# A change to a kernel

A Trainium2 kernel in raw Bass. Each change is traced through the code before it is run; then its result is given, and at the end why.

## The inputs

From the reference program:

~~~python
D_MODEL = 1024
BATCH = 1
SEQ = 512
DEPTH = 1
EPS = 1e-6
CONV_CH = 512
CONV_K = 31
N_HEADS = 8
HEAD_DIM = 64
ATT_W = N_HEADS * HEAD_DIM
N_IDX_HEADS = 4
IDX_DIM = 64
TOPK_MAX = 256
Q_BLOCK = 128
NUM_BUCKETS = 32
MAX_DISTANCE = 128
SSM_HEADS = 8
SSM_HEAD_DIM = 64
SSM_INNER = SSM_HEADS * SSM_HEAD_DIM
SSM_GROUPS = 2
SSM_STATE = 128
SSM_CONV_K = 4
SSM_XBC = SSM_INNER + 2 * SSM_GROUPS * SSM_STATE
CHUNK = 128
D_MIX = CONV_CH + ATT_W + SSM_INNER
COL_SIZES = [CONV_CH, CONV_CH,
             ATT_W, ATT_W, ATT_W,
             N_IDX_HEADS * IDX_DIM, IDX_DIM, N_IDX_HEADS,
             SSM_INNER, SSM_XBC, SSM_HEADS]
SPLITS = [int(v) for v in np.cumsum(COL_SIZES)[:-1]]
D_IN = int(sum(COL_SIZES))
D_FF = 2816
FFN_CONV_K = 3
kernel_name = "hybrid_conv_dsa_ssd_block"
_drawn_inputs = setup_inputs
def setup_inputs(seed: int = 0) -> dict:
    key = jax.random.key(seed)
    ks = jax.random.split(key, 24)
    f32 = jnp.float32
    nrm = lambda k, shape, scale: jax.random.normal(k, shape, f32) * scale
    gain = lambda k, shape: 1.0 + 0.05 * jax.random.normal(k, shape, f32)
    dt0 = jnp.exp(jax.random.uniform(ks[14], (DEPTH, SSM_HEADS), f32, math.log(1e-3), math.log(1e-1)))
    return {
        "x": jax.random.normal(ks[0], (BATCH, SEQ, D_MODEL), f32),
        "rel_bias": nrm(ks[1], (NUM_BUCKETS, N_HEADS), 0.1),
        "norm_mix_g": gain(ks[2], (DEPTH, D_MODEL)),
        "w_in": nrm(ks[3], (DEPTH, D_MODEL, D_IN), D_MODEL ** -0.5),
        "conv_dw_w": nrm(ks[4], (DEPTH, CONV_K, CONV_CH), CONV_K ** -0.5),
        "conv_dw_b": nrm(ks[5], (DEPTH, CONV_CH), 0.02),
        "conv_ln_g": gain(ks[6], (DEPTH, CONV_CH)),
        "conv_ln_b": nrm(ks[7], (DEPTH, CONV_CH), 0.02),
        "q_norm_g": gain(ks[8], (DEPTH, HEAD_DIM)),
        "k_norm_g": gain(ks[9], (DEPTH, HEAD_DIM)),
        "ssm_conv_w": nrm(ks[10], (DEPTH, SSM_CONV_K, SSM_XBC), SSM_CONV_K ** -0.5),
        "ssm_conv_b": nrm(ks[11], (DEPTH, SSM_XBC), 0.02),
        "dt_bias": dt0 + jnp.log(-jnp.expm1(-dt0)),
        "a_log": jnp.log(jax.random.uniform(ks[12], (DEPTH, SSM_HEADS), f32, 1.0, 16.0)),
        "d_skip": gain(ks[13], (DEPTH, SSM_HEADS)),
        "ssm_norm_g": gain(ks[15], (DEPTH, SSM_INNER)),
        "w_out": nrm(ks[16], (DEPTH, D_MIX, D_MODEL), D_MIX ** -0.5),
        "norm_ffn_g": gain(ks[17], (DEPTH, D_MODEL)),
        "w_up": nrm(ks[18], (DEPTH, D_MODEL, 2 * D_FF), D_MODEL ** -0.5),
        "ffn_conv_w": nrm(ks[19], (DEPTH, FFN_CONV_K, 2 * D_FF), FFN_CONV_K ** -0.5),
        "ffn_conv_b": nrm(ks[20], (DEPTH, 2 * D_FF), 0.02),
        "w_down": nrm(ks[21], (DEPTH, D_FF, D_MODEL), D_FF ** -0.5),
    }
def setup_inputs(seed=0):
    import zlib
    import numpy as np
    out = dict(_drawn_inputs(seed))
    spreads = {}
    factors = {'rel_bias': 7.377,
     'conv_dw_b': 4.379,
     'conv_ln_g': 2.891,
     'conv_ln_b': 8.0,
     'q_norm_g': 8.0,
     'k_norm_g': 8.0,
     'ssm_conv_b': 3.871,
     'd_skip': 4.747,
     'ffn_conv_b': 4.471}
    for name, (base, spread) in spreads.items():
        noise = np.random.default_rng([zlib.crc32(name.encode()), seed]).standard_normal(out[name].shape)
        drawn = base * np.exp(spread * noise) if base else spread * noise
        out[name] = __import__('jax').numpy.asarray(drawn.astype(out[name].dtype))
    for name, factor in factors.items():
        out[name] = (out[name] * factor).astype(out[name].dtype)
    return out
~~~

## The kernel

This version passes the check below. Parts that the changes do not touch are left out, as marked.

~~~python
from contextlib import ExitStack
import numpy as np
import concourse.bass as bass
from concourse import mybir
ALU = mybir.AluOpType
ACT = mybir.ActivationFunctionType
AX_X = mybir.AxisListType.X
F32 = mybir.dt.float32
F32R = mybir.dt.float32r
BF16 = mybir.dt.bfloat16
P = 128
SEQ, DM = 512, 1024
NT = SEQ // P
KD = DM // P
EPS = 1e-6
CONV_CH, CONV_K = 512, 31
NH, HD = 8, 64
NIH, ID = 4, 64
TOPK = 128
NBUCKET, MAXDIST = 32, 128
SH, SP_, SG, SK = 8, 64, 2, 4
D_FF, FK = 2816, 3
NF = D_FF // P
COLS = np.cumsum([0, CONV_CH, CONV_CH, 512, 512, 512, NIH * ID, ID, NIH, 512, 1024, SH])
C_CA, C_CG, C_Q, C_K, C_V, C_IQ, C_IK, C_IW, C_Z, C_XBC, C_DT = [int(v) for v in COLS[:-1]]
MASKED = -3.0e38
TAKEN = -3.3e38
NG = 640
R_CB, R_LG, R_LB, R_SW, R_SB, R_FB = 0, 4, 8, 12, 44, 52
R_QG, R_KG = 96, 97
N_ROW0 = 98
R_CW = N_ROW0
R_FW = R_CW + CONV_K * 4
N_PRM = R_FW + FK * 2 * NF
MIX_TILE = {"att": 4, "conv": 0, "ssm": 8}
CHUNKS = [("iq", 0)]
for what in "qkv":
# ... lines 38 to 44 left out
NSLOT = 2
def bucket_onehot():
    n = np.maximum(511 - np.arange(NG), 0)
    nf = np.maximum(n, 1).astype(np.float32)
    half = NBUCKET // 2
    large = half + (np.log(nf / np.float32(half)) / np.float32(np.log(MAXDIST / half))
                    * np.float32(NBUCKET - half)).astype(np.int32)
    b = np.where(n < half, n, np.minimum(large, NBUCKET - 1))
    return (np.arange(NBUCKET)[:, None] == b[None, :]).astype(np.float32)
TOP_SLOTS = (9, 34)
DW_SLOTS = (38, 49, 69)
SSD_SLOTS = (67, 71, 76, 80)
DW_POOL = 1
POOL_COLS = 640
POOL_LO = [c for c in range(UP0) if CHUNKS[c] not in (("k", 1), ("v", 1))]
def make_plan():
    slots = [[("mg", n // 4, n % 4)] for n in range(4 * UP0)]
    front = [[] for _ in slots]
    def put(n, *steps):
        slots[n] += steps
    fill = [[] for _ in slots]
# ... lines 66 to 68 left out
    def spread(steps, a, b):
        for i, st_ in enumerate(steps):
            fill[a + i * (b - a + 1) // len(steps)].append(st_)
    at = {c: 4 * n for n, c in enumerate(CHUNKS[:UP0])}
# ... lines 73 to 80 left out
    spread(rounds, *TOP_SLOTS)
    put(TOP_SLOTS[1] + 1, ("sel",))
    put(1, ("gtab",))
    for h in range(NH):
        put(11 + h, ("tbias", h))
    for w, what in enumerate("qk"):
        n = at[(what, 1)]
        for t in range(NT):
# ... lines 89 to 125 left out
        put(n, ("xbase", m))
        put(n + 1, *[("xtap", m, i) for i in range(1, SK)])
    s0 = at[("z", 0)] + 2
    put(s0, ("silux",), ("cs",))
    put(s0 + 1, *[("xt", t) for t in range(NT)])
    for t in range(NT):
        put(at[("z", 1)] + 1 + t, ("ev", "z", t))
    put(at[("z", 1)] + 5, ("siluz",))
    for t, n in enumerate(SSD_SLOTS):
        put(n, ("csr", t))
        front[n + 1].append(("seg", t))
        put(n + 1, ("ssd", t))
        front[n + 2].append(("sct", t))
# ... lines 139 to 161 left out
PLAN = [("norm", t) for t in range(NT)] + [("hi", 0), ("lo", 0)]
PLAN += [("wsplit",), ("prm",)] + make_plan()
def make_groups():
    acc, aux, out, step = [], [], [], {}
    n = n_out = 0
    def group(*key):
        nonlocal n
        acc.append(key)
        n += 1
        step[key] = n
    for s in PLAN:
        k = s[0]
        if k in ("prm", "tbias", "idx", "score", "turn", "ln", "lnT", "qkT", "cs", "iwT",
                 "yT"):
            aux.append(s)
        elif k in ("norm", "h2"):
# ... lines 178 to 186 left out
            step[("pv", s[2])] = n_out
        elif k == "xt":
            aux.append(("xs", s[1]))
        elif k == "csr":
            aux += [("csr", s[1], 0), ("csr", s[1], 1)]
        elif k == "ssd":
            aux.append(("gt2", s[1]))
            if s[1] < NT - 1:
# ... lines 195 to 230 left out
HIGH = []
# ... lines 232 to 234 left out
    elif s[0] in ("attout", "ssdT"):
# ... lines 236 to 239 left out
FFN_BANK = [(len(ACC) + i) % 4 for i in range(4)]
ROUND0 = [(len(ACC) + i) // 4 for i in range(4)]
RING = {}
# ... lines 243 to 245 left out
DOWN_BANK = [7, 4, 5, 6] + FFN_BANK
DRAINS = [(len(ACC) + 3 - b) // 4 for b in range(4)]
DRAINS += [sum(RING[g][2] == b for g in AUX) for b in (4, 5, 6)] + [len(OUT)]
def build(nc, x, rel_bias, norm_mix_g, w_in, conv_dw_w, conv_dw_b, conv_ln_g, conv_ln_b, q_norm_g,
          k_norm_g, ssm_conv_w, ssm_conv_b, dt_bias, a_log, d_skip, ssm_norm_g, w_out, norm_ffn_g,
          w_up, ffn_conv_w, ffn_conv_b, w_down, onehot, out):
    x, out = x[0], out[0]
    w_in, w_out, w_up, w_down = w_in[0], w_out[0], w_up[0], w_down[0]
    gdram = nc.dram_tensor("distance_table", (NH, NG), F32, kind="Internal").ap()
    with ExitStack() as ctx:
        base = (nc.sbuf_base + 63) // 64 * 64
        top = [base]
        def at(name, shape, dt, offset=None):
            size = (int(np.prod(shape[1:])) * (2 if dt == BF16 else 4) + 31) // 32 * 32
            if offset is None:
                offset = top[0]
                top[0] += size
            return nc.alloc_sbuf_tensor_at(name, shape, dt, offset=offset)
        def region(kb):
            o = top[0]
            top[0] += int(kb * 1024)
            return o
        K = 1024
        ident = at("ident", [P, P], F32)
        tri = at("tri", [P, P], F32)
        neg_l = at("neg_l", [P, P], F32)
        neg_q = at("neg_q", [P, P], F32)
        ones = at("ones", [P, P], F32)
        prm = at("prm", [P, N_PRM], F32)
# ... lines 275 to 282 left out
        r1, r3, r4, r5, r6, r7, rs = (region(kb) for kb in (16, 16, 16, 10.5, 16, 16, 8))
# ... lines 284 to 289 left out
        ws_lo = at("small_lo", [P, KD, ID + 12], F32R, r4 + 9216)
        oneh = at("onehot_sb", [NBUCKET, NG], F32, r7)
        relb = at("relb", [NBUCKET, NH], F32, r7 + 2560)
        gsb = at("gsb", [NH, NG], F32, r7 + 3 * K)
        jrev = at("jrev", [P, P], F32, r7 + 6 * K)
        trev = at("trev", [P, NH, 512], F32, r6)
        tbias = at("tbias", [P, NH, 512], F32, r2)
        iqT = at("iqT", [P, 2, SEQ], F32, r3)
        ikT = at("ikT", [P, SEQ], F32, r3 + 4 * K)
        iwT = at("iwdtT", [P, SEQ], F32, rs + 2 * K)
# ... lines 300 to 319 left out
        xd = at("xd", [P, 512], F32, r5 + 4 * K)
        xdd = at("xdd", [P, 512], F32, r5 + 6 * K)
        yb = at("yb", [P, 512], F32, r5 + 8 * K)
        xskip = at("xskip", [P, 512], F32)[:, :]
        tapped = [dump, xskip]
        gssm = at("gssm", [P, 512], F32)
        dec = at("dec", [P, SH, P], F32, rs)
        sct = at("sct", [P, SH, P], F32, rs + 4 * K)
        ssm_hi = at("ssm_hi", [P, 4, SEQ], F32R, r4)
        ssm_lo = at("ssm_lo", [P, 4, SEQ], F32R, r4 + 8 * K)
        u_in = at("u_in", [P, 4, SEQ], F32, r7)
# ... lines 331 to 345 left out
        MIX = {"att": (att_hi, att_lo), "conv": (conv_hi, conv_lo), "ssm": (ssm_hi, ssm_lo)}
        free = [0]
        def col(n):
            free[0] += n
            return st[:, free[0] - n:free[0]]
# ... lines 351 to 355 left out
        dtx, dte, dtu, dtl, dtv, dta = (col(32) for _ in range(6))
# ... lines 357 to 359 left out
        csx, ecs = col(96), col(96)
# ... lines 361 to 367 left out
        bank = [ctx.enter_context(nc.psum_tensor(f"bank{b}", [P, 512], F32)) for b in range(8)]
        def sem(name):
            return ctx.enter_context(nc.semaphore(name))
        s_x = [sem(f"x_landed{t}") for t in range(NT)]
        s_const, s_rows, s_small, s_hbc, s_oneh = (
            sem(n) for n in ("consts_made", "rows_landed", "small_landed",
                             "head_params_landed", "onehot_landed"))
        s_gout, s_trev, s_x2, s_yout, s_gm, s_gf = (
            sem(n) for n in ("gtable_stored", "trev_landed", "x2_landed", "y_stored",
                             "gm_row_landed", "gf_row_landed"))
        w_landed = [sem(f"w_landed{n}") for n in range(NSLOT)]
        w_hi_ready, w_lo_ready = sem("w_hi_ready"), sem("w_lo_ready")
        pool_lo_ready = sem("pool_lo_ready")
        ws_hi_ready, ws_lo_ready = sem("ws_hi_ready"), sem("ws_lo_ready")
        acc_step, aux_done, out_done = sem("acc_step"), sem("aux_done"), sem("out_done")
# ... lines 383 to 386 left out
        xn_ready = sem("xn_ready")
# ... lines 388 to 398 left out
        xbase_ready, xtap_ready, xbc_ready = sem("xbase_ready"), sem("xtap_ready"), sem("xbc_ready")
        z_ready = sem("z_ready")
        csx_ready, ecs_ready = sem("csx_ready"), sem("ecs_ready")
        seg_ready, dec_ready, sct_ready = sem("seg_ready"), sem("dec_ready"), sem("sct_ready")
        xd_ready = sem("xd_ready")
        yg_ready, yss_ready, yms_ready, yrs_ready, yn_ready = (
            sem(n) for n in ("yg_ready", "yss_ready", "yms_ready", "yrs_ready", "yn_ready"))
# ... lines 406 to 415 left out
        def ps(*key):
            return bank[RING[key][2]]
        def finished(eng, *key):
            ring, n = RING[key][:2]
            if ring in ("acc", "out"):
                eng.wait_ge(acc_step if ring == "acc" else out_done, STEP[key])
            else:
                eng.wait_ge(aux_done, n + 1)
        def evacuated(eng, *key):
            eng.wait_ge(drained[RING[key][2]], RING[key][3] + 1)
        def drain(ins, *key):
            ins.then_inc(drained[RING[key][2]], 1)
        def claim(eng, *key):
            if RING[key][3]:
                eng.wait_ge(drained[RING[key][2]], RING[key][3])
# ... lines 431 to 443 left out
        def part_lo(eng, c, ready):
            cols = slice(0, POOL_COLS) if ready is pool_lo_ready else \
                slice(POOL_COLS if c in POOL_LO else 0, 2048)
            eng.wait_ge(w_hi_ready, c + 1)
            slot = c % NSLOT
            eng.tensor_tensor(wlo[:, slot, cols], wraw[:, slot, cols],
                              whi[:, slot, cols].bitcast(F32), ALU.subtract).then_inc(ready, 1)
        @block.sync
        def _(sp):
            def load(c):
                what, i = CHUNKS[c]
                if c >= NSLOT:
                    sp.wait_ge(w_lo_ready, c - NSLOT + 1)
                    if c - NSLOT in POOL_LO:
                        sp.wait_ge(pool_lo_ready, POOL_LO.index(c - NSLOT) + 1)
                slot = wraw[:, c % NSLOT, :]
                done = w_landed[c % NSLOT]
                if what in ("iq", "xbc"):
                    c0 = C_IQ if what == "iq" else C_XBC + 256 * i
                    src = w_in[:, c0:c0 + 256].rearrange("(k p) n -> p k n", p=P)
                    dst = slot.rearrange("p (k n) -> p k n", k=KD)
                    for a in (0, 4):
                        sp.dma_start(dst[:, a:a + 4], src[:, a:a + 4]).then_inc(done, 16)
                elif what in ("conv", "up"):
                    w, ca, cg = (w_in, C_CA, C_CG) if what == "conv" else (w_up, 0, D_FF)
                    dst = slot.rearrange("p (k s n) -> p k s n", k=KD, s=2)
                    for s, c0 in enumerate((cg, ca)):
                        src = w[:, c0 + P * i:c0 + P * i + P].rearrange("(k p) n -> p k n", p=P)
                        sp.dma_start(dst[:, :, s], src).then_inc(done, 16)
                elif what == "down":
                    dst = slot.rearrange("p (k n) -> p k n", k=2)
                    for k in range(2):
                        r = P * (2 * i + k)
                        sp.dma_start(dst[:, k], w_down[r:r + P, :]).then_inc(done, 16)
                else:
                    if what == "out":
                        src = w_out[P * MIX_TILE[i[0]]:P * (MIX_TILE[i[0]] + 4),
                                    512 * i[1]:512 * i[1] + 512]
                    else:
                        c0 = {"q": C_Q, "k": C_K, "v": C_V, "z": C_Z}[what]
                        src = w_in[512 * i:512 * i + 512, c0:c0 + 512]
                    src = src.rearrange("(k p) n -> p k n", p=P)
                    dst = slot.rearrange("p (k n) -> p k n", k=4)
                    for a in (0, 2):
                        sp.dma_start(dst[:, a:a + 2], src[:, a:a + 2]).then_inc(done, 16)
            def put_rows(r, v):
                sp.dma_start(rows[r % P:r % P + v.shape[0], r // P, :], v).then_inc(s_rows, 16)
            def vec(v):
                return v.rearrange("o (r c) -> (o r) c", c=P)
# ... lines 493 to 518 left out
            for s in PLAN:
                if s[0] == "lo" and s[1] + NSLOT < UP0 + 2:
                    load(s[1] + NSLOT)
                elif s[0] == "gtab":
                    evacuated(sp, "gt", 0)
                    evacuated(sp, "gt", 1)
                    sp.dma_start(gdram, gsb[:, :]).then_inc(s_gout, 16)
                    sp.wait_ge(s_gout, 16)
                    finished(sp, "hT", NT - 1, 1)
                    src = bass.AP(gdram.tensor, 0, [[1, P], [NG, NH], [1, 512]])
                    sp.dma_start(trev[:, :, :], src).then_inc(s_trev, 16)
                elif s == ("xt", 0):
                    sp.wait_ge(tm_ready, NT * NH)
                    for t in range(NT):
                        sp.dma_start(x2[:, t, :], x[P * t:P * t + P, :]).then_inc(s_x2, 16)
                elif s == ("ssdT", NT - 1):
                    evacuated(sp, "yT", NT - 1)
                    sp.dma_start(gf_row[:, :], norm_ffn_g.to_broadcast([P, DM])).then_inc(s_gf, 16)
            with sp.Fori(0, NF // 2 - 1) as n:
                for s in range(2):
# ... lines 539 to 554 left out
        def _(pool):
            n_link = [0]
            def link(ins):
                n_link[0] += 1
                ins.then_inc(pool_step, 1)
                pool.wait_ge(pool_step, n_link[0])
# ... lines 561 to 565 left out
            link(pool.affine_select(out=tri[:, :], in_=ones[:, :], compare_op=ALU.is_ge, fill=0.0,
                                    base=0, pattern=[[1, P]], channel_multiplier=-1))
            link(pool.memset(neg_l[:, :], 0.0))
            link(pool.memset(jrev[:, :], 0.0))
            link(pool.affine_select(out=neg_q[:, :], in_=neg_l[:, :], compare_op=ALU.is_ge,
                                    fill=MASKED, base=0, pattern=[[-1, P]], channel_multiplier=1))
            link(pool.affine_select(out=neg_l[:, :], in_=neg_l[:, :], compare_op=ALU.is_ge,
                                    fill=MASKED, base=0, pattern=[[1, P]], channel_multiplier=-1))
            pool.affine_select(out=jrev[:, :], in_=jrev[:, :], compare_op=ALU.not_equal, fill=1.0,
                               base=-(P - 1), pattern=[[1, P]], channel_multiplier=1)\
                .then_inc(s_const, 1)
            def inverse_root(out_, in_, ready):
                n = out_.free_size()
                pool.tensor_tensor(out_, in_, half_neg[:, 0:n], ALU.pow).then_inc(ready, 1)
            for s in PLAN:
# ... lines 581 to 590 left out
                elif k == "score":
                    _, i, b, h = s
                    W = P * (b + 1)
                    if i == 0:
                        finished(pool, "qkT", "k", 3)
                        for hh in range(NH):
                            evacuated(pool, "tbias", hh)
                    if i >= 2:
                        evacuated(pool, "score", i - 2, *divmod(i - 2, NH))
                    if b:
# ... lines 601 to 632 left out
                    def per_head(ap):
                        return ap.unsqueeze(2).to_broadcast([P, SH, SP_])
# ... lines 635 to 652 left out
        def _(act):
            n_link = [0]
            def link(ins):
                n_link[0] += 1
                ins.then_inc(act_step, 1)
                act.wait_ge(act_step, n_link[0])
            def high(out_, in_):
                act.activation(out_, in_, ACT.Copy).then_inc(hi_evac, 1)
            def take(dst, *key):
                finished(act, *key)
                drain(act.activation(dst, ps(*key)[:, :], ACT.Copy), *key)
            def split_hi(c):
                act.wait_ge(w_landed[c % NSLOT], 32 * (c // NSLOT + 1))
                if c >= NSLOT:
                    act.wait_ge(acc_step, STEP[("chunk", c - NSLOT)])
                act.activation(whi[:, c % NSLOT, :], wraw[:, c % NSLOT, :], ACT.Copy)\
                    .then_inc(w_hi_ready, 1)
            act.dma_start(gm_row[:, :], norm_mix_g.to_broadcast([P, DM])).then_inc(s_gm, 16)
            act.wait_ge(s_const, 1)
            act.activation(warm[:, 0:1], half_neg[:, 0:1], ACT.Square)
            def norm_hi(dst, key, t):
                for g in range(2):
                    finished(act, key, t, g)
                    high(dst[:, 4 * g:4 * g + 4, P * t:P * t + P],
                         ps(key, t, g)[:, :].rearrange("p (k q) -> p k q", k=4))
            for s in PLAN:
                k = s[0]
                if k == "prm":
                    finished(act, "prm")
                    drain(act.activation(prm[:, :], ps("prm")[:, 0:N_PRM], ACT.Copy), "prm")
                elif k == "gtab":
                    for i in range(2):
                        finished(act, "gt", i)
                        n = 512 if i == 0 else NG - 512
                        drain(act.activation(gsb[:, 512 * i:512 * i + n], ps("gt", i)[0:NH, 0:n],
                                             ACT.Copy), "gt", i)
                elif k == "norm":
                    t = s[1]
                    act.wait_ge(s_x[t], 16)
                    act.activation(xn[:, t, :], x_sb[:, t, :], ACT.Square,
# ... lines 693 to 695 left out
                elif k == "wsplit":
                    norm_hi(hhi, "hT", NT - 1)
                    act.wait_ge(s_small, 48)
                    act.activation(ws_hi[:, :, :], ws_raw[:, :, :], ACT.Copy).then_inc(ws_hi_ready, 1)
                elif k == "ev":
                    _, what, i = s
# ... lines 702 to 707 left out
                                             ACT.Copy), "ik", 0)
                        continue
                    dst = {"iq": iqT, "v": v_tok, "z": z_tok, "cg": u_acc, "ca": u_in}.get(what)
                    take(dst[:, i, :], what, i)
                elif k == "glu":
                    j = s[1]
                    evacuated(act, "cg", j)
# ... lines 715 to 723 left out
                elif k == "hi":
                    split_hi(s[1])
                elif k == "tbias":
                    finished(act, *s)
                    drain(act.activation(tbias[:, s[1], :], ps(*s)[:, :], ACT.Copy), *s)
                elif k == "idx":
                    _, b, h = s
                    i = (b - 1) * NIH + h
                    W = P * (b + 1)
# ... lines 733 to 781 left out
                elif k == "evT":
# ... lines 783 to 788 left out
                    W = P * (b + 1)
# ... lines 790 to 794 left out
                         ps("pv", b)[:, :].rearrange("p (j q) -> p j q", j=4))
# ... lines 796 to 799 left out
                elif k == "cs":
                    act.wait_ge(csx_ready, 1)
                    act.activation(ecs, csx, ACT.Exp).then_inc(ecs_ready, 1)
                elif k == "seg":
                    t = s[1]
                    for g in range(SG):
                        act.wait_ge(seg_ready, SG * t + g + 1)
                        d = dec[:, 4 * g:4 * g + 4, :]
                        act.activation(d, d, ACT.Exp).then_inc(dec_ready, 1)
                elif k == "ssd":
                    t = s[1]
# ... lines 811 to 882 left out
        def _(dve):
            n_link = [0]
            def link(ins):
                n_link[0] += 1
                ins.then_inc(dve_step, 1)
                dve.wait_ge(dve_step, n_link[0])
            def wait_high(key):
                dve.wait_ge(hi_evac, HIGH.index(key) + 1)
            def norm_lo(key, t):
                for g in range(2):
                    dve.wait_ge(hi_evac, HIGH.index((key, t, g)) + 1)
                    c = (slice(None), slice(4 * g, 4 * g + 4), slice(P * t, P * t + P))
                    drain(dve.tensor_tensor(hlo[c], ps(key, t, g)[:, :]
                                            .rearrange("p (k q) -> p k q", k=4),
                                            hhi[c].bitcast(F32), ALU.subtract), key, t, g)
            for s in PLAN:
# ... lines 899 to 919 left out
                    drain(dve.tensor_copy(iwdt, ps("iwT")[:, 0:12 * NT]
                                          .rearrange("p (t c) -> p t c", c=12)), "iwT")
# ... lines 922 to 960 left out
                elif k == "idx":
                    _, b, h = s
                    i = (b - 1) * NIH + h
                    W = P * (b + 1)
# ... lines 965 to 987 left out
                elif k == "sel":
                    for b in (1, 2, 3):
                        W = P * (b + 1)
# ... lines 991 to 1016 left out
                elif k == "score":
                    _, i, b, h = s
                    W = P * (b + 1)
# ... lines 1020 to 1035 left out
                                            ps("pv", b)[:, :].rearrange("p (j q) -> p j q", j=4),
# ... lines 1037 to 1049 left out
                        drain(ins, "xbc", m)
                elif k == "cs":
                    finished(dve, "cs")
                    drain(dve.tensor_copy(csx[:, 0:64], ps("cs")[:, 0:64]), "cs")
                    evacuated(dve, "cs")
                    dve.tensor_tensor(csx[:, 64:96], csx[:, 32:64], csx[:, 0:32], ALU.subtract)\
                        .then_inc(csx_ready, 1)
                elif k == "seg":
                    t = s[1]
                    for g in range(SG):
                        d = dec[:, 4 * g:4 * g + 4, :]
                        finished(dve, "csr", t, g)
                        dve.wait_ge(csx_ready, 1)
                        if t:
                            evacuated(dve, "gt2", t - 1)
                        c = SH * t + 4 * g
                        drain(dve.tensor_tensor(
                            d, ps("csr", t, g)[:, :].rearrange("p (h l) -> p h l", h=4),
                            csx[:, c:c + 4].unsqueeze(2).to_broadcast([P, 4, P]), ALU.subtract),
                            "csr", t, g)
                        evacuated(dve, "csr", t, g)
                        dve.tensor_tensor(d, d, neg_l[:, :].unsqueeze(1).to_broadcast([P, 4, P]),
                                          ALU.add).then_inc(seg_ready, 1)
                elif k == "sct":
                    t = s[1]
                    if t:
                        finished(dve, "yd", t - 1)
                    finished(dve, "gt2", t)
                    for g in range(SG):
                        dve.wait_ge(dec_ready, SG * t + g + 1)
                        ins = dve.tensor_tensor(
                            sct[:, 4 * g:4 * g + 4, :],
                            ps("gt2", t)[:, P * g:P * g + P].unsqueeze(1).to_broadcast([P, 4, P]),
                            dec[:, 4 * g:4 * g + 4, :], ALU.mult)
                        if g == SG - 1:
                            drain(ins, "gt2", t)
                elif k == "ssdout":
# ... lines 1087 to 1099 left out
                    drain(dve.tensor_tensor(yb[:, :], ps("yd", t)[:, :], other, ALU.add),
                          "yd", t)
# ... lines 1102 to 1172 left out
                    drain(dve.tensor_scalar(u_tok[:, t, :], ps("ln", t)[:, :], mv[:, t, 0:1],
                                            lnr[:, t:t + 1], ALU.subtract, ALU.mult), "ln", t)
# ... lines 1175 to 1234 left out
        def _(pe):
            def product(o, terms, first=True, last=True):
                n = len(terms)
                for i, (whi_, wlo_, mhi, mlo) in enumerate(terms):
                    for q, (a, b) in enumerate(((whi_, mhi), (whi_, mlo), (wlo_, mhi))):
                        ins = pe.matmul(o, a, b, start=first and i == 0 and q == 0,
                                        stop=last and i == n - 1 and q == 2)
                return ins
            def turn(o, in_):
                n = in_.shape[0]
                return pe.transpose(o, in_, ident[0:n, 0:n])
            def channels(c, v, o, ks):
                h, l = (w[:, c % NSLOT, :].rearrange("p (k s n) -> p k s n", k=KD, s=2)
                        for w in (whi, wlo))
                return product(o, [(h[:, kk, v], l[:, kk, v], hhi[:, kk, :], hlo[:, kk, :])
                                   for kk in ks], first=ks[0] == 0, last=ks[-1] == KD - 1)
            def turn_norm(src, key, t):
                for g in range(2):
                    if key == "h2T":
                        pe.wait_ge(x2n_ready, 2 * t + g + 1)
                    claim(pe, key, t, g)
                    for kk in range(4):
                        ins = turn(ps(key, t, g)[:, P * kk:P * kk + P],
                                   src[:, t, P * (4 * g + kk):P * (4 * g + kk) + P])
                    ins.then_inc(aux_done, 1)
            for s in PLAN:
# ... lines 1261 to 1277 left out
                elif k == "small":
                    pe.wait_ge(ws_lo_ready, 1)
                    claim(pe, "ik", 0)
                    product(ps("ik", 0)[0:ID + 12, :],
                            [(ws_hi[:, kk, :], ws_lo[:, kk, :], hhi[:, kk, :], hlo[:, kk, :])
                             for kk in range(KD)]).then_inc(aux_done, 1)
                elif k == "iwT":
                    evacuated(pe, "ik", 0)
                    claim(pe, *s)
                    for t in range(NT):
                        ins = pe.transpose(ps(*s)[:, 12 * t:12 * t + 12],
                                           iwT[ID:ID + 12, P * t:P * t + P],
                                           ident[ID:ID + 12, ID:ID + 12])
                    ins.then_inc(aux_done, 1)
                elif k == "gtab":
                    pe.wait_ge(s_oneh, 32)
                    for i in range(2):
                        claim(pe, "gt", i)
                        n = 512 if i == 0 else NG - 512
                        pe.matmul(ps("gt", i)[0:NH, 0:n], relb[:, :], oneh[:, 512 * i:512 * i + n],
                                  start=True, stop=True).then_inc(aux_done, 1)
                elif k == "mg":
                    _, c, q = s
# ... lines 1301 to 1341 left out
                                  first=whole or i == 0, last=whole or i == 1)
                    if whole or i == 1 or q == 3:
                        ins.then_inc(acc_step, 1)
                elif k == "tbias":
                    pe.wait_ge(s_trev, 16)
                    claim(pe, *s)
                    pe.matmul(ps(*s)[:, :], jrev[:, :], trev[:, s[1], :], start=True, stop=True)\
                        .then_inc(aux_done, 1)
                elif k == "idx":
                    _, b, h = s
                    r = slice(ID * (h % 2), ID * (h % 2) + ID)
# ... lines 1353 to 1355 left out
                    pe.matmul(ps(*s)[:, 0:P * (b + 1)], iqT[r, h // 2, P * b:P * b + P],
                              ikT[r, 0:P * (b + 1)], start=True, stop=True).then_inc(aux_done, 1)
                elif k == "qkT":
                    tok = q_tok if s[1] == "q" else k_tok
                    pe.wait_ge(qkn_ready, NT * ("qk".index(s[1]) + 1))
                    claim(pe, *s)
                    for t in range(NT):
                        ins = turn(ps(*s)[:, P * t:P * t + P], tok[:, t, P * s[2]:P * s[2] + P])
                    ins.then_inc(aux_done, 1)
                elif k == "score":
                    _, i, b, h = s
# ... lines 1367 to 1389 left out
                        ins = pe.matmul(ps("pv", b)[r, P * (h // 2):P * (h // 2) + P],
                                        v_tok[:, j, HD * h:HD * h + HD],
                                        probT[:, i % 2, P * j:P * j + P], start=j == 0, stop=j == b)
                    ins.then_inc(out_done, 1)
                elif k == "xt":
# ... lines 1395 to 1397 left out
                    for j in range(4):
                        ins = turn(ps("xs", t)[:, P * j:P * j + P], xbcT[:, j, P * t:P * t + P])
                    ins.then_inc(aux_done, 1)
                elif k == "cs":
                    pe.wait_ge(dta_ready, 1)
                    claim(pe, "cs")
                    pe.matmul(ps("cs")[:, 0:32], tri[:, :], dta, start=True, stop=True)
                    pe.matmul(ps("cs")[:, 32:64], ones[:, :], dta, start=True, stop=True)\
                        .then_inc(aux_done, 1)
                elif k == "csr":
                    t = s[1]
                    for g in range(SG):
                        claim(pe, "csr", t, g)
                        for h in range(4):
                            c = SH * t + 4 * g + h
                            ins = pe.matmul(ps("csr", t, g)[:, P * h:P * h + P],
                                            dta[:, c:c + 1].to_broadcast([P, P]), tri[:, :],
                                            start=True, stop=True)
                        ins.then_inc(aux_done, 1)
                elif k == "ssd":
                    t = s[1]
                    q = slice(P * t, P * t + P)
                    claim(pe, "gt2", t)
                    for g in range(SG):
                        ins = pe.matmul(ps("gt2", t)[:, P * g:P * g + P], xbcT[:, 4 + g, q],
                                        xbcT[:, 6 + g, q], start=True, stop=True)
                    ins.then_inc(aux_done, 1)
                    if t < NT - 1:
                        claim(pe, "bt", t)
                        for g in range(SG):
                            ins = turn(ps("bt", t)[:, P * g:P * g + P], xbcT[:, 4 + g, q])
                        ins.then_inc(aux_done, 1)
                elif k == "yd":
                    t = s[1]
# ... lines 1432 to 1434 left out
                    claim(pe, "yd", t)
                    for h in range(SH):
                        c = slice(SP_ * h, SP_ * h + SP_)
                        ins = pe.matmul(ps("yd", t)[:, c], sct[:, h, :], xd[:, c], start=True,
                                        stop=True)
                    ins.then_inc(out_done, 1)
                    if t:
                        evacuated(pe, "st", t - 1)
                        claim(pe, "yo", t)
                        for g in range(SG):
                            c = slice(256 * g, 256 * g + 256)
                            ins = pe.matmul(ps("yo", t)[:, c], xbcT[:, 6 + g, q], state[:, c],
                                            start=True, stop=True)
                        ins.then_inc(aux_done, 1)
                    if t < NT - 1:
                        evacuated(pe, "bt", t)
# ... lines 1451 to 1507 left out
_INS = ["x", "rel_bias", "norm_mix_g", "w_in", "conv_dw_w", "conv_dw_b", "conv_ln_g", "conv_ln_b",
        "q_norm_g", "k_norm_g", "ssm_conv_w", "ssm_conv_b", "dt_bias", "a_log", "d_skip",
        "ssm_norm_g", "w_out", "norm_ffn_g", "w_up", "ffn_conv_w", "ffn_conv_b", "w_down"]
def kernel(**inputs):
    import concourse.bacc as bacc
    from concourse.bass_utils import run_bass_kernel_spmd
    nc = bacc.Bacc("TRN2", target_bir_lowering=False, num_devices=1)
    arrays = {f"in_{n}": np.ascontiguousarray(inputs[n]) for n in _INS}
    arrays["in_onehot"] = bucket_onehot()
    args = [nc.dram_tensor(n, a.shape, mybir.dt.from_np(a.dtype), kind="ExternalInput").ap()
            for n, a in arrays.items()]
    out = nc.dram_tensor("out_x", (1, SEQ, DM), F32, kind="ExternalOutput").ap()
    build(nc, *args, out)
    r = run_bass_kernel_spmd(nc, [arrays], core_ids=[0])
    return r.results[0]["out_x"]
~~~

## The check

Each version is built for the chip and then run in the instruction-level simulator with its race detector on. The run must end, and the outputs must be finite and agree with the reference within bounds. A version can fail by a data race, a semaphore race, a deadlock, NaN or inf, wrong values, a read of memory that it has not written, or a refusal by the build. The simulator fills memory that was never written with NaN and refuses most reads of bytes that still belong to an earlier tile.

## Change 1, to the kernel above

~~~diff
--- before.py
+++ after.py
@@ -54,6 +54,7 @@
 TOP_SLOTS = (9, 34)
 DW_SLOTS = (38, 49, 69)
 SSD_SLOTS = (67, 71, 76, 80)
+CSL_SLOTS = (64, 64, 70, 74)
 DW_POOL = 1
 POOL_COLS = 640
 POOL_LO = [c for c in range(UP0) if CHUNKS[c] not in (("k", 1), ("v", 1))]
@@ -81,8 +82,8 @@
     spread(rounds, *TOP_SLOTS)
     put(TOP_SLOTS[1] + 1, ("sel",))
     put(1, ("gtab",))
-    for h in range(NH):
-        put(11 + h, ("tbias", h))
+    put(9, ("tbias",))
+    put(20, ("cs",))
     for w, what in enumerate("qk"):
         n = at[(what, 1)]
         for t in range(NT):
@@ -126,13 +127,14 @@
         put(n, ("xbase", m))
         put(n + 1, *[("xtap", m, i) for i in range(1, SK)])
     s0 = at[("z", 0)] + 2
-    put(s0, ("silux",), ("cs",))
+    put(s0, ("silux",))
     put(s0 + 1, *[("xt", t) for t in range(NT)])
     for t in range(NT):
         put(at[("z", 1)] + 1 + t, ("ev", "z", t))
     put(at[("z", 1)] + 5, ("siluz",))
+    for t, n in enumerate(CSL_SLOTS):
+        put(n, ("csl", t))
     for t, n in enumerate(SSD_SLOTS):
-        put(n, ("csr", t))
         front[n + 1].append(("seg", t))
         put(n + 1, ("ssd", t))
         front[n + 2].append(("sct", t))
@@ -171,7 +173,7 @@
         step[key] = n
     for s in PLAN:
         k = s[0]
-        if k in ("prm", "tbias", "idx", "score", "turn", "ln", "lnT", "qkT", "cs", "iwT",
+        if k in ("prm", "idx", "score", "turn", "ln", "lnT", "qkT", "cs", "iwT",
                  "yT"):
             aux.append(s)
         elif k in ("norm", "h2"):
@@ -187,8 +189,6 @@
             step[("pv", s[2])] = n_out
         elif k == "xt":
             aux.append(("xs", s[1]))
-        elif k == "csr":
-            aux += [("csr", s[1], 0), ("csr", s[1], 1)]
         elif k == "ssd":
             aux.append(("gt2", s[1]))
             if s[1] < NT - 1:
@@ -251,7 +251,8 @@
           w_up, ffn_conv_w, ffn_conv_b, w_down, onehot, out):
     x, out = x[0], out[0]
     w_in, w_out, w_up, w_down = w_in[0], w_out[0], w_up[0], w_down[0]
-    gdram = nc.dram_tensor("distance_table", (NH, NG), F32, kind="Internal").ap()
+    gdram = nc.dram_tensor("distance_table", (P, NH, NG), F32, kind="Internal").ap()
+    cdram = nc.dram_tensor("decay_rows", (NT * SH, P), F32, kind="Internal").ap()
     with ExitStack() as ctx:
         base = (nc.sbuf_base + 63) // 64 * 64
         top = [base]
@@ -290,9 +291,7 @@
         ws_lo = at("small_lo", [P, KD, ID + 12], F32R, r4 + 9216)
         oneh = at("onehot_sb", [NBUCKET, NG], F32, r7)
         relb = at("relb", [NBUCKET, NH], F32, r7 + 2560)
-        gsb = at("gsb", [NH, NG], F32, r7 + 3 * K)
-        jrev = at("jrev", [P, P], F32, r7 + 6 * K)
-        trev = at("trev", [P, NH, 512], F32, r6)
+        gsb = at("gsb", [P, NG], F32, r7 + 3 * K)
         tbias = at("tbias", [P, NH, 512], F32, r2)
         iqT = at("iqT", [P, 2, SEQ], F32, r3)
         ikT = at("ikT", [P, SEQ], F32, r3 + 4 * K)
@@ -323,8 +322,8 @@
         xskip = at("xskip", [P, 512], F32)[:, :]
         tapped = [dump, xskip]
         gssm = at("gssm", [P, 512], F32)
-        dec = at("dec", [P, SH, P], F32, rs)
-        sct = at("sct", [P, SH, P], F32, rs + 4 * K)
+        dec = at("dec", [P, 2, SH, P], F32, rs)
+        csT = at("csT", [NT * SH, P], F32, r7 + 6 * K)
         ssm_hi = at("ssm_hi", [P, 4, SEQ], F32R, r4)
         ssm_lo = at("ssm_lo", [P, 4, SEQ], F32R, r4 + 8 * K)
         u_in = at("u_in", [P, 4, SEQ], F32, r7)
@@ -372,8 +371,8 @@
         s_const, s_rows, s_small, s_hbc, s_oneh = (
             sem(n) for n in ("consts_made", "rows_landed", "small_landed",
                              "head_params_landed", "onehot_landed"))
-        s_gout, s_trev, s_x2, s_yout, s_gm, s_gf = (
-            sem(n) for n in ("gtable_stored", "trev_landed", "x2_landed", "y_stored",
+        s_gout, s_tbias, s_x2, s_yout, s_gm, s_gf = (
+            sem(n) for n in ("gtable_stored", "tbias_landed", "x2_landed", "y_stored",
                              "gm_row_landed", "gf_row_landed"))
         w_landed = [sem(f"w_landed{n}") for n in range(NSLOT)]
         w_hi_ready, w_lo_ready = sem("w_hi_ready"), sem("w_lo_ready")
@@ -399,6 +398,9 @@
         xbase_ready, xtap_ready, xbc_ready = sem("xbase_ready"), sem("xtap_ready"), sem("xbc_ready")
         z_ready = sem("z_ready")
         csx_ready, ecs_ready = sem("csx_ready"), sem("ecs_ready")
+        s_cst = sem("decay_rows_stored")
+        s_csr = [sem(f"decay_rows_landed{t}") for t in range(NT)]
+        segx_ready = sem("segx_ready")
         seg_ready, dec_ready, sct_ready = sem("seg_ready"), sem("dec_ready"), sem("sct_ready")
         xd_ready = sem("xd_ready")
         yg_ready, yss_ready, yms_ready, yrs_ready, yn_ready = (
@@ -519,14 +521,15 @@
             for s in PLAN:
                 if s[0] == "lo" and s[1] + NSLOT < UP0 + 2:
                     load(s[1] + NSLOT)
-                elif s[0] == "gtab":
-                    evacuated(sp, "gt", 0)
-                    evacuated(sp, "gt", 1)
-                    sp.dma_start(gdram, gsb[:, :]).then_inc(s_gout, 16)
-                    sp.wait_ge(s_gout, 16)
-                    finished(sp, "hT", NT - 1, 1)
-                    src = bass.AP(gdram.tensor, 0, [[1, P], [NG, NH], [1, 512]])
-                    sp.dma_start(trev[:, :, :], src).then_inc(s_trev, 16)
+                elif s[0] == "csl":
+                    t = s[1]
+                    sp.wait_ge(s_cst, 16)
+                    if t < 2:
+                        finished(sp, "pv", NT - 1)
+                    else:
+                        finished(sp, "yd", t - 2)
+                    src = bass.AP(cdram.tensor, SH * P * t, [[0, P], [P, SH], [1, P]])
+                    sp.dma_start(dec[:, t % 2, :, :], src).then_inc(s_csr[t], 16)
                 elif s == ("xt", 0):
                     sp.wait_ge(tm_ready, NT * NH)
                     for t in range(NT):
@@ -566,13 +569,10 @@
             link(pool.affine_select(out=tri[:, :], in_=ones[:, :], compare_op=ALU.is_ge, fill=0.0,
                                     base=0, pattern=[[1, P]], channel_multiplier=-1))
             link(pool.memset(neg_l[:, :], 0.0))
-            link(pool.memset(jrev[:, :], 0.0))
             link(pool.affine_select(out=neg_q[:, :], in_=neg_l[:, :], compare_op=ALU.is_ge,
                                     fill=MASKED, base=0, pattern=[[-1, P]], channel_multiplier=1))
-            link(pool.affine_select(out=neg_l[:, :], in_=neg_l[:, :], compare_op=ALU.is_ge,
-                                    fill=MASKED, base=0, pattern=[[1, P]], channel_multiplier=-1))
-            pool.affine_select(out=jrev[:, :], in_=jrev[:, :], compare_op=ALU.not_equal, fill=1.0,
-                               base=-(P - 1), pattern=[[1, P]], channel_multiplier=1)\
+            pool.affine_select(out=neg_l[:, :], in_=neg_l[:, :], compare_op=ALU.is_ge,
+                               fill=MASKED, base=0, pattern=[[1, P]], channel_multiplier=-1)\
                 .then_inc(s_const, 1)
             def inverse_root(out_, in_, ready):
                 n = out_.free_size()
@@ -593,8 +593,7 @@
                     W = P * (b + 1)
                     if i == 0:
                         finished(pool, "qkT", "k", 3)
-                        for hh in range(NH):
-                            evacuated(pool, "tbias", hh)
+                        pool.wait_ge(s_tbias, 16)
                     if i >= 2:
                         evacuated(pool, "score", i - 2, *divmod(i - 2, NH))
                     if b:
@@ -684,8 +683,12 @@
                     for i in range(2):
                         finished(act, "gt", i)
                         n = 512 if i == 0 else NG - 512
-                        drain(act.activation(gsb[:, 512 * i:512 * i + n], ps("gt", i)[0:NH, 0:n],
+                        drain(act.activation(gsb[:, 512 * i:512 * i + n], ps("gt", i)[:, 0:n],
                                              ACT.Copy), "gt", i)
+                    for i in range(2):
+                        evacuated(act, "gt", i)
+                    act.dma_start(gdram, gsb[:, :].unsqueeze(1).to_broadcast([P, NH, NG]))\
+                        .then_inc(s_gout, 16)
                 elif k == "norm":
                     t = s[1]
                     act.wait_ge(s_x[t], 16)
@@ -708,6 +711,8 @@
                                              ACT.Copy), "ik", 0)
                         continue
                     dst = {"iq": iqT, "v": v_tok, "z": z_tok, "cg": u_acc, "ca": u_in}.get(what)
+                    if (what, i) == ("ca", 3):
+                        act.wait_ge(s_cst, 16)
                     take(dst[:, i, :], what, i)
                 elif k == "glu":
                     j = s[1]
@@ -724,8 +729,10 @@
                 elif k == "hi":
                     split_hi(s[1])
                 elif k == "tbias":
-                    finished(act, *s)
-                    drain(act.activation(tbias[:, s[1], :], ps(*s)[:, :], ACT.Copy), *s)
+                    act.wait_ge(s_gout, 16)
+                    act.wait_ge(xn_ready, NT)
+                    src = bass.AP(gdram.tensor, P - 1, [[NG - 1, P], [P * NG, NH], [1, 512]])
+                    act.dma_start(tbias[:, :, :], src).then_inc(s_tbias, 16)
                 elif k == "idx":
                     _, b, h = s
                     i = (b - 1) * NIH + h
@@ -800,11 +807,13 @@
                 elif k == "cs":
                     act.wait_ge(csx_ready, 1)
                     act.activation(ecs, csx, ACT.Exp).then_inc(ecs_ready, 1)
+                    evacuated(act, "cs")
+                    act.dma_start(cdram, csT[:, :]).then_inc(s_cst, 16)
                 elif k == "seg":
                     t = s[1]
                     for g in range(SG):
                         act.wait_ge(seg_ready, SG * t + g + 1)
-                        d = dec[:, 4 * g:4 * g + 4, :]
+                        d = dec[:, t % 2, 4 * g:4 * g + 4, :]
                         act.activation(d, d, ACT.Exp).then_inc(dec_ready, 1)
                 elif k == "ssd":
                     t = s[1]
@@ -1050,37 +1059,31 @@
                         drain(ins, "xbc", m)
                 elif k == "cs":
                     finished(dve, "cs")
-                    drain(dve.tensor_copy(csx[:, 0:64], ps("cs")[:, 0:64]), "cs")
-                    evacuated(dve, "cs")
+                    link(dve.tensor_copy(csx[:, 0:64], ps("cs")[:, 0:64]))
+                    drain(dve.tensor_copy(csT[:, :], ps("cs")[0:NT * SH, 64:64 + P]), "cs")
                     dve.tensor_tensor(csx[:, 64:96], csx[:, 32:64], csx[:, 0:32], ALU.subtract)\
                         .then_inc(csx_ready, 1)
                 elif k == "seg":
                     t = s[1]
                     for g in range(SG):
-                        d = dec[:, 4 * g:4 * g + 4, :]
-                        finished(dve, "csr", t, g)
+                        d = dec[:, t % 2, 4 * g:4 * g + 4, :]
+                        dve.wait_ge(s_csr[t], 16)
                         dve.wait_ge(csx_ready, 1)
-                        if t:
-                            evacuated(dve, "gt2", t - 1)
                         c = SH * t + 4 * g
-                        drain(dve.tensor_tensor(
-                            d, ps("csr", t, g)[:, :].rearrange("p (h l) -> p h l", h=4),
-                            csx[:, c:c + 4].unsqueeze(2).to_broadcast([P, 4, P]), ALU.subtract),
-                            "csr", t, g)
-                        evacuated(dve, "csr", t, g)
+                        dve.tensor_tensor(d, d, csx[:, c:c + 4].unsqueeze(2).to_broadcast([P, 4, P]),
+                                          ALU.subtract).then_inc(segx_ready, 1)
+                        dve.wait_ge(segx_ready, SG * t + g + 1)
                         dve.tensor_tensor(d, d, neg_l[:, :].unsqueeze(1).to_broadcast([P, 4, P]),
                                           ALU.add).then_inc(seg_ready, 1)
                 elif k == "sct":
                     t = s[1]
-                    if t:
-                        finished(dve, "yd", t - 1)
                     finished(dve, "gt2", t)
                     for g in range(SG):
                         dve.wait_ge(dec_ready, SG * t + g + 1)
+                        d = dec[:, t % 2, 4 * g:4 * g + 4, :]
                         ins = dve.tensor_tensor(
-                            sct[:, 4 * g:4 * g + 4, :],
-                            ps("gt2", t)[:, P * g:P * g + P].unsqueeze(1).to_broadcast([P, 4, P]),
-                            dec[:, 4 * g:4 * g + 4, :], ALU.mult)
+                            d, ps("gt2", t)[:, P * g:P * g + P].unsqueeze(1)
+                            .to_broadcast([P, 4, P]), d, ALU.mult)
                         if g == SG - 1:
                             drain(ins, "gt2", t)
                 elif k == "ssdout":
@@ -1294,7 +1297,9 @@
                     for i in range(2):
                         claim(pe, "gt", i)
                         n = 512 if i == 0 else NG - 512
-                        pe.matmul(ps("gt", i)[0:NH, 0:n], relb[:, :], oneh[:, 512 * i:512 * i + n],
+                        pe.matmul(ps("gt", i)[:, 0:n],
+                                  relb[:, :].unsqueeze(2).to_broadcast([NBUCKET, NH, P // NH]),
+                                  oneh[:, 512 * i:512 * i + n],
                                   start=True, stop=True).then_inc(aux_done, 1)
                 elif k == "mg":
                     _, c, q = s
@@ -1342,11 +1347,6 @@
                                   first=whole or i == 0, last=whole or i == 1)
                     if whole or i == 1 or q == 3:
                         ins.then_inc(acc_step, 1)
-                elif k == "tbias":
-                    pe.wait_ge(s_trev, 16)
-                    claim(pe, *s)
-                    pe.matmul(ps(*s)[:, :], jrev[:, :], trev[:, s[1], :], start=True, stop=True)\
-                        .then_inc(aux_done, 1)
                 elif k == "idx":
                     _, b, h = s
                     r = slice(ID * (h % 2), ID * (h % 2) + ID)
@@ -1402,18 +1402,9 @@
                     pe.wait_ge(dta_ready, 1)
                     claim(pe, "cs")
                     pe.matmul(ps("cs")[:, 0:32], tri[:, :], dta, start=True, stop=True)
-                    pe.matmul(ps("cs")[:, 32:64], ones[:, :], dta, start=True, stop=True)\
-                        .then_inc(aux_done, 1)
-                elif k == "csr":
-                    t = s[1]
-                    for g in range(SG):
-                        claim(pe, "csr", t, g)
-                        for h in range(4):
-                            c = SH * t + 4 * g + h
-                            ins = pe.matmul(ps("csr", t, g)[:, P * h:P * h + P],
-                                            dta[:, c:c + 1].to_broadcast([P, P]), tri[:, :],
-                                            start=True, stop=True)
-                        ins.then_inc(aux_done, 1)
+                    pe.matmul(ps("cs")[:, 32:64], ones[:, :], dta, start=True, stop=True)
+                    pe.matmul(ps("cs")[0:NT * SH, 64:64 + P], dta, tri[:, :], start=True,
+                              stop=True).then_inc(aux_done, 1)
                 elif k == "ssd":
                     t = s[1]
                     q = slice(P * t, P * t + P)
@@ -1435,7 +1426,7 @@
                     claim(pe, "yd", t)
                     for h in range(SH):
                         c = slice(SP_ * h, SP_ * h + SP_)
-                        ins = pe.matmul(ps("yd", t)[:, c], sct[:, h, :], xd[:, c], start=True,
+                        ins = pe.matmul(ps("yd", t)[:, c], dec[:, t % 2, h, :], xd[:, c], start=True,
                                         stop=True)
                     ins.then_inc(out_done, 1)
                     if t:
~~~

### Trace

1. Hunks in order.
- `CSL_SLOTS = (64, 64, 70, 74)` is added. Eight `("tbias", h)` steps become one `("tbias",)` at slot 9. `("cs",)` moves from `s0` to slot 20. `("csl", t)` replaces `("csr", t)`.
- `tbias` and `csr` leave the aux list.
- `gdram` becomes (128, 8, 640), and `cdram` (32, 128) is new.
- `gsb` is now [128, 640]; `jrev` and `trev` go.
- `dec` becomes [P, 2, 8, 128] at `rs`, `sct` goes, and `csT` sits at `r7 + 6K`.
- Semaphores: `s_tbias` replaces `s_trev`; `s_cst`, four `s_csr` and `segx_ready` are new.
- SP loses the gtab DMAs and gains the csl loads. Pool drops `jrev`, and its score step waits on `s_tbias`.
- ACT issues the table store, the tbias load and the cs store, and waits at `("ca", 3)`.
- DVE changes cs, seg and sct. PE changes gt, cs and yd, and loses tbias and csr.

2. Do the bias values survive? The stationary operand `relb[:, :].unsqueeze(2).to_broadcast([NBUCKET, NH, P // NH])` has 8 × 16 = 128 columns, and column m carries head m // 16. So `gsb[p]` is the table of head p // 16. The store writes `gdram[p, hh, :] = gsb[p]`, so flat row R = 8p + hh holds head R // 128. The load offset is 127 + 639p + 81920h + k, which is row 128h + p, column 127 − p + k. For p=0, k=511 the column is 638; for p=127, k=0 it is 0. Both are below 640. For h=7, p=127 the row is 1023, the last. The old path gave `trev[127-m] = g[h, 127-m+k]` through `jrev`. The values are identical.

3. Is the gt matmul legal? K = 32, M = 128, N = 512 then 128, one bank each, fp32 out. The step-0 dimension is on the free side. ACT reads `ps("gt", i)[:, 0:n]` on 128 partitions, all written. `gsb` spans r7+3072 to r7+5632, clear of `relb`, which ends at 2592, and of `csT` at 6144.

4. Are the table DMAs ordered? ACT waits `evacuated(act, "gt", i)` for both halves before the store, so the writes to `gsb` have completed. `act.wait_ge(s_gout, 16)` precedes the load. The Trainium skill's DMA page says two DMAs on one queue are not ordered and that only the full count of 16 means the data landed; this wait is that count. Each DMA makes about 1024 rows over 16 engines, far below 65,535 descriptors.

5. What does the tbias load overwrite? `tbias` is at `r2`, whose earlier tenant is on lines left out. The guard is `act.wait_ge(xn_ready, NT)`. The old order came through `finished(sp, "hT", NT - 1, 1)`. If `r2` held the x tiles, four normalised tiles end their reads. The lines that show the tenant and the increments per tile are left out; nothing printed contradicts the wait.

6. Do the readers of `tbias` wait? Pool's first score has `pool.wait_ge(s_tbias, 16)`, with one increment of 16. The old eight `evacuated` waits go with the eight drains, and `DRAINS` is recomputed from `AUX`. Claims use the same ring, so no stale count remains.

7. Pool constants: `neg_q` is linked before `neg_l` is rewritten in place, and that last instruction raises `s_const`. The removed `jrev` operation carried the increment before. `tri`, `ones` and `neg_q` are all linked earlier.

8. The cs step. Three matmuls write one bank: [128, 0:32], [128, 32:64] and [0:32, 64:192], each a complete group with `start=True`. A later start clears flag bits over the bank but not data, by the Trainium skill's PSUM page, so nothing is lost. Row c of the third is sum over p of `dta[p,c] * tri[p,l]`, which is the row the old csr broadcast produced. `dta` is 32 columns wide, matching NT*SH = 32.

9. DVE at cs: `link(...)` waits on its own completion before `csx[:, 64:96]` reads `csx`. The copy to `csT` covers all 32 × 128 and carries the only drain. ACT waits `evacuated(act, "cs")` before storing `csT`.

10. Can slot 20 deadlock? PE waits `dta_ready`, and DVE waits `finished(dve, "cs")`. If dta's steps stood after slot 20 the engines would block. Those plan lines are left out. `iwT` reads the early small projection, so an early position is plausible; the printed lines show no cycle.

11. Is `csT` safe at r7+6K? `u_in` row 3 covers r7+6K to r7+8K. ACT waits `s_cst` at `("ca", 3)` before writing it, so the store has finished reading. ACT itself issues that store at slot 20. A `ca` 3 step before it would hang, but the list starts with iq and then the q, k, v loop, so conv falling later is the likely order; the rest of `CHUNKS` is left out. `jrev`, the old tenant, is gone.

12. The csl loads. `cdram` offset 1024t, steps [[0,128],[128,8],[1,128]]: for t=3 the last element is 3072 + 896 + 127 = 4095, the final one. `dec` takes 2·8·128·4 = 8192 bytes, exactly `rs`'s 8 KiB. SP waits `s_cst` 16, then for t=0,1 `finished(sp, "pv", NT - 1)`, which closes attention's use through its last product. Other `rs` tenants are partly left out; `iwT` at `rs + 2K` was consumed early.

13. Reuse of `dec`: t=2 lands in half 0 after `finished(sp, "yd", 0)`, and t=3 in half 1 after yd 1. yd is the last reader of its half, after sct and the Exp, so the removed `evacuated(dve, "gt2", t - 1)` and `finished(dve, "yd", t - 1)` are covered. Each t has its own `s_csr[t]`, so counts cannot mix.

14. Can SP's blocking starve weights? At slot 70 SP waits for yd 0, whose chain starts with seg at 68 and sct at 69; at slot 74 it waits for yd 1, with seg at 72 and sct at 73. `load(s[1] + NSLOT)` runs two chunks ahead, so chunks near those slots (17 and 18) appear issued already. yd t−2 never needs `s_csr[t]`. No cycle appears.

15. seg and sct on DVE: for t=0, `segx_ready` reaches 1 and 2 against waits 1 and 2; for t=3, 7 and 8. `seg_ready` feeds the Exp, and `dec_ready` feeds sct at the same counts. sct has one PSUM input and one SBUF input, writing in place with equal element order, so it is safe. yd reads `dec[:, t % 2, h, :]`; its wait stands on lines 1432 to 1434, left out, and the producer still drains `gt2` with its last half.

16. Weighing: no printed line yields a fault. The riskiest new access is the csl load into a reused half of `dec`, closed by `finished(sp, "yd", t - 2)`; next come `tbias` over `r2` behind `xn_ready` and the early cs. The remaining risk lies in tenants and plan positions on lines left out. The forecast is a pass.

Verdict before the run: it passes the check (chance of passing: 77 in 100).

### Result

The version was refused by the build.

~~~text
AssertionError: matmul: the stationary operand (lhsT) lowers to [[8, 32], [1, 8], [0, 16]], which must be a [K, M] pattern with exactly one free dimension (got 3 dims including the partition dim); slice or rearrange lhsT so its free dims merge (the compiler back end: "RHS AP can only have one free dimension")
  line 1511, in kernel: build(nc, *args, out)
  line 1237, in build: @block.tensor
  line 1300, in _: pe.matmul(ps("gt", i)[:, 0:n],
~~~

## Trying a fix

The build refuses the `gt` matmul because its stationary operand lowers to `[[8, 32], [1, 8], [0, 16]]`. The 32 `relb` partitions step by one row of 8; the free side keeps two dimensions, eight heads at step 1 and sixteen repeats at step 0. They do not merge: the address moves by 0 fifteen times and then by 1, which no single step and count can produce. The added `relb[:, :].unsqueeze(2).to_broadcast([NBUCKET, NH, P // NH])` sets this off. The store and load need 128 table rows in that head order, so this repair supplies a contiguous 32 × 128 operand. ACT can build it at its own `gtab` step, where it already waits for this matmul. The other printed changed operands, `dta` and `dec[:, t % 2, h, :]`, have one free dimension each.

~~~diff
--- before.py
+++ after.py
@@ -293,4 +293,5 @@
         relb = at("relb", [NBUCKET, NH], F32, r7 + 2560)
         gsb = at("gsb", [P, NG], F32, r7 + 3 * K)
+        relx = at("relx", [NBUCKET, P], F32, r7 + 6 * K)
         tbias = at("tbias", [P, NH, 512], F32, r2)
         iqT = at("iqT", [P, 2, SEQ], F32, r3)
@@ -399,4 +400,5 @@
         z_ready = sem("z_ready")
         csx_ready, ecs_ready = sem("csx_ready"), sem("ecs_ready")
+        relx_ready = sem("relx_ready")
         s_cst = sem("decay_rows_stored")
         s_csr = [sem(f"decay_rows_landed{t}") for t in range(NT)]
@@ -681,4 +683,8 @@
                     drain(act.activation(prm[:, :], ps("prm")[:, 0:N_PRM], ACT.Copy), "prm")
                 elif k == "gtab":
+                    act.wait_ge(s_oneh, 32)
+                    act.activation(relx[:, :].rearrange("p (h r) -> p h r", h=NH),
+                                   relb[:, :].unsqueeze(2).to_broadcast([NBUCKET, NH, P // NH]),
+                                   ACT.Copy).then_inc(relx_ready, 1)
                     for i in range(2):
                         finished(act, "gt", i)
@@ -1295,9 +1301,10 @@
                 elif k == "gtab":
                     pe.wait_ge(s_oneh, 32)
+                    pe.wait_ge(relx_ready, 1)
                     for i in range(2):
                         claim(pe, "gt", i)
                         n = 512 if i == 0 else NG - 512
                         pe.matmul(ps("gt", i)[:, 0:n],
-                                  relb[:, :].unsqueeze(2).to_broadcast([NBUCKET, NH, P // NH]),
+                                  relx[:, :],
                                   oneh[:, 512 * i:512 * i + n],
                                   start=True, stop=True).then_inc(aux_done, 1)
~~~

`relx[:, :]` lowers to one free dimension of 128 and keeps head m // 16 in column m. Its 512 bytes take the place of the removed `jrev`; `csT` overwrites them only after `finished(dve, "cs")`, a later `aux_done` count than both `gt` matmuls. The new PE wait on ACT follows plan order, so a cycle is unlikely. The greater risk is a fault that the refusal hid: the early `cs`, the `tbias` guard or a tenant on left-out lines. Chance of passing: 77 in 100.

The patched version passed the check.

The run confirms that `relx[:, :]` is accepted as the stationary operand and that the early `cs`, the reused half of `dec` and the shared bytes at `r7 + 6 * K` pass the check; the patched version was not run on a chip. The patch cures the fault and keeps the change whole. It adds one copy on ACT, and PE now waits for that copy before the `gt` matmuls.

## Why change 1 failed

The deciding rule comes from the message: the stationary operand must be a [K, M] pattern with exactly one free dimension. Before the change the same matmul took `relb[:, :]` itself, eight contiguous columns, and wrote only partitions 0 to 7. The removed csr matmul did broadcast, but `dta[:, c:c + 1].to_broadcast([P, P])` repeats a single column, so one free dimension at step 0 was enough.

On a chip. The build refuses this version, so no program exists and nothing reaches a chip.

The trace in hindsight. Step 3 went wrong. It asked whether the gt matmul is legal, counted K = 32, M = 128, and closed on "The step-0 dimension is on the free side." That shows that the partition dimension is intact; it says nothing of how many free dimensions the stationary operand has. Step 2 had already worked out "column m carries head m // 16", which no single step and count can produce: the address moves by 0 fifteen times and then by 1. Step 16's "no printed line yields a fault" falls with step 3, since the refused matmul is printed in the diff.

The stationary operands in the removed lines were a hint: `relb[:, :]`, `jrev[:, :]`, `ones[:, :]`, `sct[:, h, :]` and the one-column broadcast of `dta` each have one free dimension.

Step 11 looked at what follows `csT` at `r7 + 6 * K`. In the patched version `relx` stands there before it, so the order of those two matters as well: DVE writes `csT` after `finished(dve, "cs")`, and PE reaches that count only after the `gt` matmuls have read `relx`.

To carry over. When a change gives a matmul a broadcast or rearranged stationary operand, write its pattern as [step, count] pairs and check that the free pairs merge into one; a repeat of each element inside a wider row does not.
